# A change to a kernel

A Trainium2 kernel in Tile. Each change is traced through the code before it is run; then its result is given, and at the end why.

## The inputs

From the reference program:

~~~python
D_MODEL = 1024
BATCH = 1
SEQ = 256
DEPTH = 1
HEAD_DIM = 64
ROT_DIM = HEAD_DIM // 4
ROPE_THETA = 500000.0
QBLK = 128
DA_HEADS = 4
DA_V_DIM = 2 * HEAD_DIM
DA_QK_W = DA_HEADS * 2 * HEAD_DIM
DA_V_W = DA_HEADS * DA_V_DIM
DIL_PAIRS = ((128, 1), (512, 4), (2048, 16))
DIL_GROUPS = len(DIL_PAIRS)
DIL_HEADS = 8
DIL_W = DIL_HEADS * HEAD_DIM
IN_COLS = 2 * DA_QK_W + DA_V_W + 3 * DIL_GROUPS * DIL_W + 2 * D_MODEL
N_EXPERTS = 32
TOP_K = 4
D_FF = D_MODEL
SWIGLU_ALPHA = 1.702
SWIGLU_LIMIT = 7.0
MOE_BLK = 128
DN_ALPHA = (2 * DEPTH) ** 0.25
DN_BETA = (8 * DEPTH) ** -0.25
EPS = 1e-5
kernel_name = "hybrid_diffattn_dilated_moe_deepnorm"
_drawn_inputs = setup_inputs
def setup_inputs(seed: int = 0) -> dict:
    key = jax.random.key(seed)
    ks = jax.random.split(key, 24)
    f32 = jnp.float32
    L = DEPTH
    def nrm(k, shape, scale):
        return jax.random.normal(k, shape, f32) * scale
    return {
        "x": nrm(ks[0], (BATCH, SEQ, D_MODEL), 1.0),
        "w_in": nrm(ks[1], (L, D_MODEL, IN_COLS), D_MODEL ** -0.5),
        "b_gate": nrm(ks[2], (L, 2 * D_MODEL), 0.02),
        "lam_q1": nrm(ks[3], (L, HEAD_DIM), 0.1),
        "lam_k1": nrm(ks[4], (L, HEAD_DIM), 0.1),
        "lam_q2": nrm(ks[5], (L, HEAD_DIM), 0.1),
        "lam_k2": nrm(ks[6], (L, HEAD_DIM), 0.1),
        "subln_g": 1.0 + nrm(ks[7], (L, DA_V_DIM), 0.02),
        "w_oa": nrm(ks[8], (L, DA_V_W, D_MODEL), DA_V_W ** -0.5),
        "w_ob": nrm(ks[9], (L, DIL_W, D_MODEL), DIL_W ** -0.5),
        "w_o": nrm(ks[10], (L, D_MODEL, D_MODEL), DN_BETA * D_MODEL ** -0.5),
        "ln1_g": 1.0 + nrm(ks[11], (L, D_MODEL), 0.02),
        "ln1_b": nrm(ks[12], (L, D_MODEL), 0.02),
        "w_router": nrm(ks[13], (L, D_MODEL, N_EXPERTS), D_MODEL ** -0.5),
        "b_router": nrm(ks[14], (L, N_EXPERTS), 0.01),
        "w_gu": nrm(ks[15], (L, N_EXPERTS, D_MODEL, 2 * D_FF), D_MODEL ** -0.5),
        "b_gu": nrm(ks[16], (L, N_EXPERTS, 2 * D_FF), 0.02),
        "w_down": nrm(ks[17], (L, N_EXPERTS, D_FF, D_MODEL), DN_BETA * D_FF ** -0.5),
        "b_down": nrm(ks[18], (L, N_EXPERTS, D_MODEL), 0.02),
        "ln2_g": 1.0 + nrm(ks[19], (L, D_MODEL), 0.02),
        "ln2_b": nrm(ks[20], (L, D_MODEL), 0.02),
    }
def setup_inputs(seed=0):
    import zlib
    import numpy as np
    out = dict(_drawn_inputs(seed))
    spreads = {}
    factors = {'b_gate': 7.744,
     'lam_q1': 4.492,
     'lam_k1': 3.65,
     'lam_q2': 8.0,
     'subln_g': 5.358,
     'b_router': 4.492,
     'b_gu': 8.0,
     'b_down': 6.44,
     'ln2_g': 2.835,
     'ln2_b': 2.949}
    for name, (base, spread) in spreads.items():
        noise = np.random.default_rng([zlib.crc32(name.encode()), seed]).standard_normal(out[name].shape)
        drawn = base * np.exp(spread * noise) if base else spread * noise
        out[name] = __import__('jax').numpy.asarray(drawn.astype(out[name].dtype))
    for name, factor in factors.items():
        out[name] = (out[name] * factor).astype(out[name].dtype)
    return out
~~~

## The kernel

This version passes the check below. Parts that the changes do not touch are left out, as marked.

~~~python
from contextlib import ExitStack
import concourse.bass as bass
import concourse.tile as tile
from concourse import mybir
from concourse._compat import with_exitstack
F32 = mybir.dt.float32
F32R = mybir.dt.float32r
BF = mybir.dt.bfloat16
I32 = mybir.dt.int32
U32 = mybir.dt.uint32
AF = mybir.ActivationFunctionType
OP = mybir.AluOpType
AX = mybir.AxisListType
PSUM = bass.MemoryType.PSUM
T = 256
D = 1024
NE = 32
ALPHA = 2.0 ** 0.25
EPS = 1e-5
LAMBDA_INIT = 0.2
NEG = -1e30
TWO = {6: 2, 12: 3, 18: 4, 24: 5}
SCHED = [(0, 1), (1, 1)]
for _i in range(2, NE):
    SCHED.append((TWO[_i], 2) if _i in TWO else (_i + 4 - sum(p < _i for p in TWO), 1))
NST = 2
LATE = 20
AHEAD, PITCH = 3, 11
PARTS = (1, 4, 7, 8, 9, 11, 12)
FILLS = [(5, 6, 1), (7, 6, 1), (11, 7, 2), (12, 3, 2), (13, 2, 2), (13, 6, 1), (15, 3, 1), (18, 2, 2), (18, 5, 2)]
DIL = [(9, 5, "s00"), (9, 7, "s01"), (10, 0, "n00"), (10, 1, "s10"), (10, 2, "n01"), (10, 3, "s11"), (10, 4, "t0"),
       (10, 5, "n10", "u0"), (10, 6, "s20"), (10, 7, "n11"), (11, 0, "t1"), (11, 1, "u1", "s21"), (11, 2, "n20"),
       (11, 3, "s30"), (11, 4, "n21"), (11, 5, "s31"), (11, 6, "n30"), (11, 7, "n31"), (12, 2, "o0"), (12, 3, "t2"),
       (12, 4, "u2", "o1"), (12, 5, "t3"), (12, 6, "u3", "o2"), (12, 7, "o3")]
ORDER = [list(range(8)) + [8, 10, 9, 11], list(range(12))]
C_ID, C_IO = 0, 128
C_KEY, C_POS, C_CAP, C_IOE, C_FOLD = 256, 288, 320, 352, 384
C_KEYC, C_ECOL, C_NH = 416, 417, 418
NCONST = 419
C_TRI, C_CC, C_SS = 0, 128, 160
NFIRST = 192
@with_exitstack
def layer(ctx: ExitStack, tc: tile.TileContext, x_tok, x_t, wmix, b_gate, lam, subln, ln, lnc, w_r, b_r, *rest):
    nc = tc.nc
    EW, (b_down, consts, first, masks, out) = rest[:12], rest[12:]
    def bcast(ap):
        return bass.AP(tensor=ap.tensor, offset=ap.offset, ap=[[0, 128]] + [list(a) for a in ap.ap])
    cp = ctx.enter_context(tc.tile_pool(name="cp", bufs=1, side="left"))
    ringa = ctx.enter_context(tc.tile_pool(name="ringa", bufs=6, side="left"))
    xp = ctx.enter_context(tc.tile_pool(name="xp", bufs=1, side="right"))
    gp = ctx.enter_context(tc.tile_pool(name="gp", bufs=1, side="right"))
    xt = ringa.tile([128, 8, T], F32, tag="slot", name="xt")
    chunk0 = [ringa.tile([128, 2064], F32, tag="slot", name="w") for _ in range(2)]
    for k0, k1 in ((0, 1), (1, 2), (2, 4), (4, 6), (6, 8)):
        nc.sync.dma_start(xt[:, k0:k1], x_t[:, k0:k1])
        nc.sync.dma_start(chunk0[k0 // 4][:, k0 % 4 * 512:(k0 % 4 + k1 - k0) * 512], wmix[0, :, k0 * 512:k1 * 512])
    x1 = xp.tile([128, 2, D], F32)
    def wchunk(i):
        if i == 0:
            return chunk0
        w = [ringa.tile([128, 2064], F32, tag="slot", name="w") for _ in range(2)]
        for h in range(2):
            nc.sync.dma_start(w[h][:, 0:2048], wmix[i, :, h * 2048:h * 2048 + 2048])
        return w
    wch = {0: wchunk(0), 1: wchunk(1)}
    cst = cp.tile([128, NCONST], F32)
    nc.sync.dma_start(cst, consts)
    ident = cst[:, C_ID:C_ID + 128]
    mhalf = cst[:, C_NH:C_NH + 1]
    lrow = cp.tile([32, 128], F32)
    nc.sync.dma_start(lrow, ln)
    tri = cp.tile([128, 128], BF)
    ones = cp.tile([128, 128], BF)
    man = ctx.enter_context(tc.manual_schedule())
    nc.vector.memset(ones, 1.0)
    mix = ExitStack()
    att = ExitStack()
    mp = mix.enter_context(tc.tile_pool(name="mp", bufs=1, side="right"))
    ws = mix.enter_context(tc.tile_pool(name="ws", bufs=4, side="right"))
    att2 = ExitStack()
    early = ctx.enter_context(tc.tile_pool(name="ringe", bufs=2, side="left"))
    ap = att.enter_context(tc.tile_pool(name="ap", bufs=1, side="left"))
    sc = att2.enter_context(tc.tile_pool(name="sc", bufs=2, side="right"))
    ps1s = ExitStack()
    ps1 = ps1s.enter_context(tc.tile_pool(name="ps1", bufs=1, space=PSUM))
    cs1 = ap.tile([128, NFIRST], F32)
    nc.sync.dma_start(cs1, first)
    msk = ap.tile([128, 896], F32)
    nc.sync.dma_start(msk, masks)
    lamt = ap.tile([128, 4, 64], F32, name="lamt")
    slg = ap.tile([128, 128], F32, name="slg")
    nc.sync.dma_start(lamt.rearrange("p a d -> p (a d)"), bcast(lam))
    nc.sync.dma_start(slg, bcast(subln))
    def small(shape, name):
        return ws.tile(shape, F32, name=name, bufs=1)
    wr = small([128, 8, NE], "wr")
    brow = small([128, NE], "brow")
    csr = small([128, NE], "csr")
    wrg = small([128, 8, NE], "wrg")
    lg = small([128, 2, NE], "lg")
    lts = small([128, 128], "lts")
    eq = small([128, 2, 4, NE], "eq")
    bc = mp.tile([128, D], F32, tag="bc", name="bgate")
    def slots8(names, n):
        return [mp.tile([128, 2064], F32R, tag=f"a{i}", name=x)[:, 0:2048].rearrange("p (k t) -> p k t", k=n)
                for i, x in enumerate(names)]
    xh, xl = slots8(("xh", "xl"), 8)
    def split(h, l, src):
        nc.scalar.copy(h, src)
        nc.vector.tensor_tensor(l, src, h.bitcast(F32), op=OP.subtract)
    warm = ps1.tile([128, 128], F32, tag="s", name="warm", bufs=2)
    for i in range(31):
        nc.tensor.matmul(warm, ones, ones, start=i == 0, stop=i == 30)
    lsum = cp.tile([128, 4], F32)
    waiting = []
    def step(f):
        f()
        for d in waiting:
            d[0] -= 1
        due = [d for d in waiting if d[0] <= 0]
        waiting[:] = [d for d in waiting if d[0] > 0]
        for d in due:
            d[1]()
    def later(delay, f):
        waiting.append([delay, f])
    def drain():
        while waiting:
            waiting.pop(0)[1]()
    CH = [0, 1, 2, 3, 4, 6, 7, 9, 10, 5, 8, 11, 12, 16, 13, 14, 15, 17, 18, 19]
    SEQ = []
    for i in CH:
        SEQ += [(i, k, 0) for k in range(8)] if i < 16 else [(i, k, c) for c in range(2) for k in range(4)]
    parts, made = {}, [0]
    def fresh():
        h = ws.tile([128, 512], F32R, tag="wh", name="wh")
        l = ws.tile([128, 512], F32R, tag="wl", name="wl")
        return h, l
    def ahead(n):
        while made[0] < min(n, len(SEQ)):
            i, k, c = SEQ[made[0]]
            made[0] += 1
            if i == 0:
                split(xh[:, k], xl[:, k], xt[:, k])
            if (i, c) == (19, 0):
                if k % 2 == 0:
                    w3.append(gp.tile([128, 2, 2, 512], F32R, tag=f"g{2 + k // 2}", name="w3"))
                hl = w3[-1][:, k % 2, 0], w3[-1][:, k % 2, 1]
            else:
                hl = fresh()
            if i < 16:
                src = wch[i][k // 4][:, k % 4 * 512:k % 4 * 512 + 512]
            else:
                src = wch[i][c][:, k * 512:k * 512 + 512]
            split(*hl, src)
            parts[i, k, c] = hl
    w3 = []
    def tile_of(x, t):
        return x[..., t * 128:t * 128 + 128]
    def turn_of(x, t):
        return x[:, t:T:2]
    def classes(x):
        return x.rearrange("p (t c i) -> p c i t", t=2, c=4)
    def three(o, ah, al, hl, k, t, first, last, of=tile_of):
        h, l = of(ah[:, k], t), of(al[:, k], t)
        n = 0
        for o in o if isinstance(o, tuple) else (o,):
            cs = slice(n, n + o.shape[1])
            n = cs.stop
            nc.tensor.matmul(o, h, hl[0][:, cs], start=first, stop=False)
            nc.tensor.matmul(o, h, hl[1][:, cs], start=False, stop=False)
            nc.tensor.matmul(o, l, hl[0][:, cs], start=False, stop=last)
    def run(i, k, c, acc, ah, al, ka, first, last, of=tile_of):
        p = CH.index(i)
        s_ = SEQ.index((i, k, c)) % 8
        if s_ == (1 if p else 5) and p + 2 < len(CH):
            wch[CH[p + 2]] = wchunk(CH[p + 2])
        ahead(8 * p + s_ + 1 + AHEAD)
        def f():
            for t in range(2):
                three(acc[t], ah, al, parts[i, k, c], ka, t, first, last, of)
        step(f)
        for hook in hooks.get((p, s_), ()):
            hook()
    hooks = {}
    def at(p, s_, f):
        hooks.setdefault((p, s_), []).append(f)
    def proj(i, of=turn_of):
        acc = [ps1.tile([128, 512], F32, tag="acc", name="acc", bufs=4) for _ in range(2)]
        for k in range(8):
            run(i, k, 0, acc, xh, xl, k, k == 0, k == 7, of)
        return acc
    def proj_qk(i):
        acc = proj(i)
        stage[0] += 1
        q = qs[:, stage[0] % 2]
        for t in range(2):
            nc.scalar.copy(q[:, t], acc[t])
        qv = q.rearrange("p t (h e) -> p t h e", e=64)
        qT = ap.tile([128, 4, T], F32, tag="qkT", name="qT", bufs=6)
        def flip(t):
            p = ps1.tile([128, 4, 128], F32, tag="tp", name="tp", bufs=2)
            for c in range(4):
                nc.tensor.transpose(p[:, c], q[:, t, c * 128:c * 128 + 128], ident)
            nc.vector.tensor_copy(qT[:, :, t * 128:t * 128 + 128], p)
        for t in range(2):
            ra = ap.tile([128, 8, 16], F32, tag="ra", name="ra", bufs=2)
            rb = ap.tile([128, 8, 16], F32, tag="rb", name="rb", bufs=2)
            cc = cs1[:, C_CC + 16 * t:C_CC + 16 * t + 16][:, None, :].to_broadcast([128, 8, 16])
            s0 = cs1[:, C_SS + 16 * t:C_SS + 16 * t + 8][:, None, :].to_broadcast([128, 8, 8])
            s1 = cs1[:, C_SS + 16 * t + 8:C_SS + 16 * t + 16][:, None, :].to_broadcast([128, 8, 8])
            nc.gpsimd.tensor_tensor(ra, qv[:, t, :, 0:16], cc, op=OP.mult)
            nc.gpsimd.tensor_tensor(rb[:, :, 0:8], qv[:, t, :, 8:16], s0, op=OP.mult)
            nc.gpsimd.tensor_tensor(rb[:, :, 8:16], qv[:, t, :, 0:8], s1, op=OP.mult)
            nc.gpsimd.tensor_tensor(qv[:, t, :, 0:16], ra, rb, op=OP.add)
            later(3 + 2 * t, lambda t=t: flip(t))
        return qT
    def proj_v(i):
        acc = proj(i)
        v = vs[:, i > 2]
        for t in range(2):
            nc.scalar.copy(v[:, t], acc[t])
        return v
    def proj_vc(i, g):
        acc = proj(i, tile_of)
        for t in range(2):
            for u in range(2):
                def out(t=t, u=u):
                    nc.scalar.copy(vc[g * 64:g * 64 + 64, 2 * t + u], acc[t][u * 64:u * 64 + 64])
                later(1 + t, out) if t else out()
    def y_tile(i):
        return gp.tile([128, 2, 4, T], F32R, tag=f"g{i}", name=f"y{i}")
    ya, yb = y_tile(0), []
    qs = gp.tile([128, 2, 2, 512], F32, tag="g1", name="qs")
    vs = gp.tile([128, 2, 2, 512], F32, tag="g2", name="vs")
    stage = [0]
    vc = gp.tile([128, 4, 512], F32, tag="g3", name="vc")
    gates = []
    neglam = lsum[:, 3:4]
    def lambdas():
        scr = ap.tile([128, 64], F32, tag="ya", name="scr", bufs=2)
        for j in range(2):
            nc.vector.tensor_tensor_reduce(scr, lamt[:, 2 * j], lamt[:, 2 * j + 1], scale=1.0, scalar=0.0,
                                           op0=OP.mult, op1=OP.add, accum_out=lsum[:, j:j + 1])
        nc.scalar.activation(lsum[:, 0:2], lsum[:, 0:2], AF.Exp)
        nc.vector.tensor_scalar(lsum[:, 2:3], lsum[:, 0:1], lsum[:, 1:2], LAMBDA_INIT, op0=OP.subtract, op1=OP.add)
        nc.vector.tensor_scalar(neglam, lsum[:, 2:3], -1.0, None, op0=OP.mult)
        nc.vector.tensor_scalar(slg, slg, 1.0 - LAMBDA_INIT, None, op0=OP.mult)
        nc.vector.tensor_copy(tri, cs1[:, C_TRI:C_TRI + 128])
    def head(h):
        e = sc.tile([128, 2, 384], F32, tag="e", name="e", bufs=2)
        st = sc.tile([128, 16], F32, tag="st", name="st")
        of, MASK = (slice(0, 128), slice(128, 384)), (msk[:, 256:384], msk[:, 0:256])
        def scores(c):
            s = ps1.tile([128, 384], F32, tag="s", name="s", bufs=2)
            rs = slice(c * 64, c * 64 + 64)
            for t in range(2):
                nc.tensor.matmul(s[:, of[t]], tile_of(qa[rs, h], t), ka[rs, h, 0:128 + 128 * t], start=True, stop=True)
            for t in range(2):
                i = 2 * c + t
                nc.vector.tensor_tensor_reduce(e[:, c, of[t]], s[:, of[t]], MASK[t], scale=1.0, scalar=-3e38,
                                               op0=OP.add, op1=OP.max, accum_out=st[:, i:i + 1])
            nc.vector.tensor_scalar(st[:, 4 + 2 * c:6 + 2 * c], st[:, 2 * c:2 * c + 2], -0.125, None, op0=OP.mult)
            for t in range(2):
                i = 2 * c + t
                nc.scalar.activation(e[:, c, of[t]], e[:, c, of[t]], AF.Exp, bias=st[:, 4 + i:5 + i], scale=0.125,
                                     accum_out=st[:, 8 + i:9 + i])
        def difference():
            nc.vector.reciprocal(st[:, 12:16], st[:, 8:12])
            nc.vector.tensor_scalar(st[:, 14:16], st[:, 14:16], neglam, None, op0=OP.mult)
            for t in range(2):
                nc.vector.tensor_scalar(e[:, 1, of[t]], e[:, 1, of[t]], st[:, 14 + t:15 + t], None, op0=OP.mult)
                nc.vector.scalar_tensor_tensor(e[:, 0, of[t]], e[:, 0, of[t]], st[:, 12 + t:13 + t], e[:, 1, of[t]],
                                               op0=OP.mult, op1=OP.add)
        aT = sc.tile([128, 3, 128], F32, tag="pT", name="aT", bufs=2)
        yn = ap.tile([128, 2, 128], F32, tag="ya", name="yn", bufs=2)
        sq = sc.tile([128, 8], F32, tag="sq", name="sq")
        o = []
        def flip():
            p = ps1.tile([128, 3, 128], F32, tag="tp", name="tp", bufs=2)
            for k in range(3):
                nc.tensor.transpose(p[:, k], e[:, 0, k * 128:k * 128 + 128], ident)
            nc.scalar.copy(aT, p)
        def values():
            o.append(ps1.tile([128, 2, 128], F32, tag="s", name="o", bufs=2))
            for t in range(2):
                for k in range(1 + t):
                    nc.tensor.matmul(o[0][:, t], aT[:, t + k], va[:, k, h * 128:h * 128 + 128], start=k == 0, stop=k == t)
            for t in range(2):
                nc.scalar.activation(yn[:, t], o[0][:, t], AF.Square, accum_out=sq[:, t:t + 1])
        def norm():
            nc.vector.tensor_scalar(sq[:, 2:4], sq[:, 0:2], 1.0 / 128, EPS, op0=OP.mult, op1=OP.add)
            nc.gpsimd.tensor_tensor(sq[:, 4:6], sq[:, 2:4], mhalf.to_broadcast([128, 2]), op=OP.pow)
        def scaled():
            for t in range(2):
                nc.vector.scalar_tensor_tensor(yn[:, t], o[0][:, t], sq[:, 4 + t:5 + t], slg, op0=OP.mult, op1=OP.mult)
        def back():
            p = ps1.tile([128, 2, 128], F32, tag="tp", name="tp", bufs=2)
            for t in range(2):
                nc.tensor.transpose(p[:, t], yn[:, t], ident)
            split(ya[:, 0, h], ya[:, 1, h], p.rearrange("p a b -> p (a b)"))
        scores(0)
        for n, f in zip(PARTS, (lambda: scores(1), difference, flip, values, norm, scaled, back)):
            later(n, f)
    A = (ringa, "slot")
    G = [(gp, f"g{i}") for i in range(4)]
    SLOTS = ["e"] * 2 + ["b"] * 4 + ["c"] * 2 + [G[0], A, A, G[1], A, A, "d1", A, A, G[2], G[3], "d0", "d2"]
    NS = len(SLOTS)
    ITEMS = [(j, c) for j in range(NE) for c in ORDER[j >= LATE]]
    NORM = next(i for i in range(12 * (NE - 4), len(ITEMS)) if i % NS == SLOTS.index(G[0]))
    ITEMS.insert(NORM, "norm")
    chunks, src = {}, {}
    def slot(i, n):
        if i >= NORM + NS:
            i = NORM + 1 + (i - NORM - NS) % (NS - 1)
        s_ = SLOTS[i % NS]
        pool, tag = (rings[s_], "slot") if isinstance(s_, str) else s_
        return pool.tile([128, 2064], F32, tag=tag, name="w")[:, 0:n]
    def sources(j, idx):
        if j < NST:
            return [e[j] for e in EW]
        e = bass.ds(nc.sync.value_load(idx, min_val=0, max_val=NE - 1), 1)
        return [w[e].rearrange("o p f -> (o p) f") for w in EW]
    filled, rings, ring = [0], {"e": early}, ExitStack()
    def pool(name, bufs, side, st=ring):
        return st.enter_context(tc.tile_pool(name=name, bufs=bufs, side=side, reuse_waits="tile"))
    def scores_done():
        att.close()
        rings["b"] = pool("ringb", 4, "left")
    def fill():
# ... lines 330 to 337 left out
        if c == 0:
            src[j] = sources(j, order[0:1, j:j + 1] if j >= NST else None)
        n = 2048 if c else 2064
        w = slot(i, n)
        if j == NE - 1 and c > 9:
            for h in range(2):
                nc.sync.dma_start(w[:, h * 1024:h * 1024 + 1024].rearrange("p (k n) -> p k n", k=4),
                                  src[j][10 + h].rearrange("p (k n) -> p k n", k=4)[:, :, (c - 10) * 256:(c - 9) * 256])
        else:
            nc.sync.dma_start(w, src[j][c])
        chunks[j, c] = w
    at(11, 7, scores_done)
    for p, s_, n in FILLS:
        at(p, s_, lambda n=n: [fill() for _ in range(n)])
    qa = proj_qk(0)
    ka = proj_qk(1)
    at(2, 2, lambdas)
    va = proj_v(2)
    OFE = (slice(0, 256), slice(256, 640))
    def dilated_s(c, t):
        if t == 0:
            dil[c] = (sc.tile([128, 2, 640], F32, tag="e", name="ed", bufs=2),
                      sc.tile([128, 16], F32, tag="std", name="std", bufs=3))
        e, st = dil[c]
        n = 128 + 128 * t
        ss = [ps1.tile([128, n + 128], F32, tag="s", name="s", bufs=2) for _ in range(2)]
        for j in range(2):
            rs = slice(j * 64, j * 64 + 64)
            nc.tensor.matmul(ss[j][:, 0:n], tile_of(qg[0][rs, c], t), kg[0][rs, c, 0:n], start=True, stop=True)
            for g in range(2):
                for q in range(4):
                    nc.tensor.matmul(ss[j][32 * q:32 * q + 32, n + 64 * g:n + 64 * g + 64],
                                     qg[1 + g][rs, c, t * 128 + 32 * q:t * 128 + 32 * q + 32],
                                     classes(kg[1 + g][rs, c])[:, q], start=True, stop=True)
        for j in range(2):
            i = 2 * t + j
            x = e[:, j, OFE[t]]
            nc.vector.tensor_tensor_reduce(x, ss[j], msk[:, 256 + OFE[t].start:256 + OFE[t].stop], scale=1.0, scalar=-3e38,
                                           op0=OP.add, op1=OP.max, accum_out=st[:, i:i + 1])
            nc.vector.tensor_scalar(st[:, 4 + i:5 + i], st[:, i:i + 1], -0.125, None, op0=OP.mult)
            nc.scalar.activation(x, x, AF.Exp, bias=st[:, 4 + i:5 + i], scale=0.125, accum_out=st[:, 8 + i:9 + i])
    def dilated_n(c, t):
        e, st = dil[c]
        nc.vector.reciprocal(st[:, 12 + 2 * t:14 + 2 * t], st[:, 8 + 2 * t:10 + 2 * t])
        for j in range(2):
            nc.vector.tensor_scalar(e[:, j, OFE[t]], e[:, j, OFE[t]], st[:, 12 + 2 * t + j:13 + 2 * t + j], None,
                                    op0=OP.mult)
    def flips(c, js, ks):
        p = ps1.tile([128, len(js), len(ks), 128], F32, tag="tp", name="tp", bufs=2)
        for i, j in enumerate(js):
            for u, k in enumerate(ks):
                nc.tensor.transpose(p[:, i, u], dil[c][0][:, j, k * 128:k * 128 + 128], ident)
        to = dil[c, "T"][:, js[0]:js[-1] + 1, ks[0]:ks[-1] + 1]
        if js == (1,):
            nc.vector.tensor_copy(to, p)
        else:
            nc.scalar.copy(to, p)
    def dilated_t(c):
        dil[c, "T"] = sc.tile([128, 2, 5, 128], F32, tag="pT", name="eT", bufs=2)
        flips(c, (0, 1), (0, 1))
        flips(c, (0,), (2, 3, 4))
    def dilated_u(c):
        flips(c, (1,), (2, 3, 4))
    def dilated_o(c):
        eT = dil[c, "T"]
        if not c:
            yb.append(y_tile(1))
        o = ps1.tile([128, 2, 128], F32, tag="s", name="o", bufs=2)
        cs = [slice(c * 128 + j * 64, c * 128 + j * 64 + 64) for j in range(2)]
        for q in range(4):
            for j in range(2):
                nc.tensor.matmul(o[j * 64:j * 64 + 64, :, 32 * q:32 * q + 32], vc[:, q, cs[j]],
                                 eT[:, j, 1:5:3, 32 * q:32 * q + 32], start=q == 0, stop=False, skip_group_check=True)
        for t, k, m in ((0, 0, 0), (1, 0, 2), (1, 1, 3)):
            for j in range(2):
                nc.tensor.matmul(o[j * 64:j * 64 + 64, t], vg[:, k, cs[j]], eT[:, j, m], start=False, stop=m == 3,
                                 skip_group_check=True)
        split(yb[0][:, 0, c], yb[0][:, 1, c], o.rearrange("p a b -> p (a b)"))
    dilated = {"s": dilated_s, "n": dilated_n, "t": dilated_t, "u": dilated_u, "o": dilated_o}
    lncol = cp.tile([128, 2, 8], F32, name="lncol")
    def inputs():
        nc.sync.dma_start(bc, bcast(b_gate[0:D]))
        nc.sync.dma_start(x1, x_tok)
        nc.sync.dma_start(wr, w_r)
        nc.sync.dma_start(lncol, lnc)
        nc.sync.dma_start(brow, bcast(b_r))
    def router_sums():
        nc.gpsimd.tensor_tensor(wrg, wr, lncol[:, 0][:, :, None].to_broadcast([128, 8, NE]), op=OP.mult)
        p = ps1.tile([2, NE], F32, tag="s", name="gb", bufs=2)
        for k in range(8):
            nc.tensor.matmul(p, lncol[:, :, k], wr[:, k], start=k == 0, stop=k == 7)
        gb = small([2, NE], "gb")
        nc.vector.tensor_copy(gb, p)
        def rows():
            p = ps1.tile([128, 2, NE], F32, tag="s", name="bw", bufs=2)
            for i in range(2):
                nc.tensor.matmul(p[:, i], ident[0:2, i:i + 1].to_broadcast([2, 128]), gb, start=True, stop=True)
            nc.vector.tensor_scalar(csr, p[:, 0], -1.0, None, op0=OP.mult)
            nc.vector.tensor_tensor(brow, brow, p[:, 1], op=OP.add)
        later(2, rows)
    qg, kg, dil = [], [], {}
    for h in range(4):
        later(1 + PITCH * h, lambda h=h: head(h))
    at(6, 2, inputs)
    at(8, 2, router_sums)
    for p, s_, *what in DIL:
        at(p, s_, lambda what=what: [dilated[w[0]](*[int(a) for a in w[1:]]) for w in what])
    for g in range(3):
        qg.append(proj_qk(3 + 3 * g))
        kg.append(proj_qk(4 + 3 * g))
    vg = proj_v(5)
    proj_vc(8, 0)
    def proj_gate(g, bc):
        acc = proj(12 + g)
        if not g:
            gates.extend(gp.tile([128, 4, 512], F32, tag=f"g{i + 2}", name=f"gates{i}") for i in range(2))
        for t in range(2):
            to = acc[t] if g == 1 else gates[t][:, g]
            nc.vector.tensor_tensor(to, acc[t], bc[:, (g % 2) * 512:(g % 2) * 512 + 512], op=OP.add)
            nc.scalar.activation(to, to, AF.Tanh, scale=0.5)
        if g == 1:
            for t in range(2):
                y = gates[t][:, 1]
                nc.vector.scalar_tensor_tensor(y, acc[t], 1.0, y, op0=OP.add, op1=OP.mult)
    def accs():
        a = [[ps1.tile([128, 512], F32, tag="acc", name="acc", bufs=4) for _ in range(2)] for _ in range(2)]
        return [[a[c][t] for c in range(2)] for t in range(2)]
    m = [x.rearrange("p (u k) t -> p u k t", u=2) for x in slots8(("m0", "m1"), 8)]
    def gated(b, c, acc):
        for t in range(2):
            g = gates[t][:, 2 * b + c]
            nc.vector.scalar_tensor_tensor(g, g, 1.0, acc[t][c], op0=OP.add, op1=OP.mult)
        def flip(t):
            p = ps1.tile([128, 4, 128], F32, tag="tp", name="tp", bufs=2)
            for k in range(4):
                nc.tensor.transpose(p[:, k], gates[t][:, 2 + c, k * 128:k * 128 + 128], ident)
            ts = slice(t * 128, t * 128 + 128)
            h = m[c][:, 0, :, ts]
            nc.scalar.activation(h, p, AF.Copy, scale=0.5)
            nc.vector.scalar_tensor_tensor(m[c][:, 1, :, ts], p, 0.5, h.bitcast(F32), op0=OP.mult, op1=OP.subtract)
        if b:
            for t in range(2):
                g = gates[t][:, 2 + c]
                nc.vector.tensor_tensor(g, g, gates[t][:, c], op=OP.add)
                later(2 + t, lambda t=t: flip(t))
    def gated_product(b, yy):
        acc = accs()
        for c in range(2):
            for k in range(4):
                run(16 + b, k, c, [acc[t][c] for t in range(2)], yy[:, 0], yy[:, 1], k, k == 0, k == 3)
            if (b, c) != (0, 1):
                gated(b, c, acc)
            else:
                nc.scalar.copy(gates[0][:, 1], acc[0][1])
                nc.vector.tensor_copy(gates[1][:, 1], acc[1][1])
    proj_vc(11, 1)
    proj_gate(0, bc)
    att2.close()
    rings["c"] = pool("ringc", 2, "left")
    wk0 = pool("wk0", 1, "left")
    bc2 = wk0.tile([128, D], F32, tag="xg0", name="bgate")
    nc.sync.dma_start(bc2, bcast(b_gate[D:]))
    gated_product(0, ya)
    proj_gate(1, bc)
    proj_gate(2, bc2)
    proj_gate(3, bc2)
    gated_product(1, yb[0])
    acc = accs()
    acc[1][1] = acc[1][1][:, 0:256], ps1.tile([128, 256], F32, tag="s", name="acc", bufs=2)
    for c in range(2):
        for k in range(4):
            run(18, k, c, [acc[t][c] for t in range(2)], m[0][:, 0], m[0][:, 1], k, k == 0, False)
    top = cp.tile([128, 2, 8], F32)
    tix = cp.tile([128, 2, 8], U32)
    mkb = cp.tile([128, 2, NE], BF)
    io32 = cst[:, C_IOE:C_IOE + NE]
    rg = cp.tile([128, 4, NE], F32)
    zT0 = mp.tile([128, 2, 4, 128], F32, tag="bc", name="zT0")
    oh0 = wk0.tile([128, 2, 64 * NST], F32, tag="oh", name="oh0")
    mvs = [(cp.tile([128, 2 + t, 6], F32, name=f"bns{t}"),
            cp.tile([128, 5], F32, tag="mv", name="mv", bufs=2)) for t in range(2)]
    def normed(t, c0, c1, o):
        zs = x1[:, t, c0:c1]
        nc.vector.scalar_tensor_tensor(zs, zs, ALPHA, o, op0=OP.mult, op1=OP.add)
        nc.vector.bn_stats(mvs[t][0][:, (c0 + 256) // 512 if c0 < 768 else 2], x1[:, t, c0:c1])
    def norm_end(stt, mv):
        nc.vector.bn_aggr(mv[:, 0:2], stt)
        nc.vector.tensor_scalar(mv[:, 2:3], mv[:, 1:2], EPS, None, op0=OP.add)
        nc.gpsimd.tensor_tensor(mv[:, 3:4], mv[:, 2:3], mhalf, op=OP.pow)
    def norm_shift(mv):
        nc.vector.scalar_tensor_tensor(mv[:, 4:5], mv[:, 0:1], -1.0, mv[:, 3:4], op0=OP.mult, op1=OP.mult)
    def norm_rows(t):
        mv = mvs[t][1]
        for c in range(2):
            z = x1[:, t, c * 512:c * 512 + 512]
            nc.scalar.activation(z, z, AF.Identity, bias=mv[:, 4:5], scale=mv[:, 3:4])
    def flip_rows(t, k0, n, zT):
        p = ps1.tile([128, n, 128], F32, tag="tp", name="tp", bufs=2)
        for k in range(n):
            nc.tensor.transpose(p[:, k], x1[:, t, (k0 + k) * 128:(k0 + k) * 128 + 128], ident)
        nc.scalar.copy(zT, p)
        return zT
    lp = ps1.tile([128, 4, NE], F32, tag="s", name="lp", bufs=2)
    def into(i, l, r, start=False):
        nc.tensor.matmul(lp[:, i], l, r, start=start, stop=True, skip_group_check=True)
    def logits(lt, zT, k0):
        for k in range(zT.shape[1]):
            o = lt[32 * k:32 * k + 32, :]
            nc.tensor.matmul(o, wrg[:, k0 + k], zT[:, k], start=k0 == 0, stop=k0 > 0, skip_group_check=True)
    def logits_end(t, zT=None, k0=8):
        into(t, lts, cst[:, C_FOLD:C_FOLD + NE], t == 0)
        for k in range(k0, 8):
            into(t, zT[:, k], wrg[:, k])
    def top4(t):
        mv = mvs[t][1]
        nc.vector.scalar_tensor_tensor(lg[:, t], csr, mv[:, 0:1], lp[:, t], op0=OP.mult, op1=OP.add)
        nc.vector.scalar_tensor_tensor(lg[:, t], lg[:, t], mv[:, 3:4], brow, op0=OP.mult, op1=OP.add)
        nc.vector.max(top[:, t], lg[:, t])
        nc.vector.max_index(tix[:, t], top[:, t], lg[:, t])
        nc.vector.tensor_tensor(eq[:, t], io32[:, None, :].to_broadcast([128, 4, NE]),
                                tix[:, t, 0:4][:, :, None].to_broadcast([128, 4, NE]), op=OP.is_equal)
        with nc.allow_low_precision("zeros and ones"):
            nc.vector.tensor_reduce(mkb[:, t], eq[:, t].rearrange("p j e -> p e j"), axis=AX.X, op=OP.add)
    def ranks(t):
        if t:
            into(3, ones, mkb[:, 0])
        into(2 + t, tri, mkb[:, t])
    def places(t):
        nc.vector.scalar_tensor_tensor(rg[:, t], lp[:, 2 + t], 1.0, mkb[:, t], op0=OP.add, op1=OP.mult)
        nc.vector.tensor_tensor(oh0[:, t].rearrange("p (j i) -> p j i", j=NST),
                                cst[:, C_IO:C_IO + 64][:, None, :].to_broadcast([128, NST, 64]),
                                rg[:, t, 0:NST][:, :, None].to_broadcast([128, NST, 64]), op=OP.is_equal)
    def first_rows(t, ks):
        for k in ks:
            nc.tensor.matmul(xg0p[k % 4][:, k // 4], x1[:, t, k * 128:k * 128 + 128], oh0[:, t],
                             start=t == 0 and k < 4, stop=t == 1, skip_group_check=True)
    def first_out(k):
        g, b = lncol[:, 0, k:k + 1], lncol[:, 1, k:k + 1]
        if k % 2:
            nc.scalar.activation(xg0[:, k], xg0p[k % 4][:, k // 4], AF.Identity, bias=b, scale=g)
        else:
            nc.vector.tensor_scalar(xg0[:, k], xg0p[k % 4][:, k // 4], g, b, op0=OP.mult, op1=OP.add)
    assert not waiting
    ahead(len(SEQ))
    def w_o(t, c, ks, h=None):
        for k in ks:
            hl = parts[19, k, c]
            o = acc[t][c]
            if h is not None:
                o, hl = o[h], [x[:, h * 256:h * 256 + 256] for x in hl]
            three(o, m[1][:, 0], m[1][:, 1], hl, k, t, False, k == 3)
    zT1 = wk0.tile([128, 8, 128], F32, tag="xg0", name="zT1")
# ... lines 590 to 599 left out
    lt = ps1.tile([128, 128], F32, tag="acc", name="lt", bufs=4)
# ... lines 601 to 603 left out
    logits(lt, zT0[:, 1], 4)
    nc.scalar.copy(lts, lt)
    w_o(1, 1, range(2), 0)
    logits_end(0)
# ... lines 608 to 612 left out
    lt = ps1.tile([128, 128], F32, tag="acc", name="lt", bufs=4)
# ... lines 614 to 620 left out
    logits(lt, zT1[:, 4:6], 4)
    nc.scalar.copy(lts, lt)
    normed(1, 768, 1024, acc[1][1][1])
    norm_end(*mvs[1])
    flip_rows(1, 6, 2, zT1[:, 6:8])
    xg0p = [ps1.tile([128, 2, 128], F32, tag="acc", name="xgp0", bufs=4) for _ in range(4)]
# ... lines 627 to 634 left out
    xg0 = wk0.tile([128, 8, 64 * NST], F32, tag="xg0", name="xg0")
# ... lines 636 to 638 left out
    def second_rows(k):
        first_rows(1, [k])
        first_out(k)
# ... lines 642 to 646 left out
    def spread(which, i):
        p = ps1.tile([128, 512], F32, tag="tp", name="lnp", bufs=2)
        for q in range(4):
            r = 16 * which + 4 * i + q
            nc.tensor.matmul(p[:, q * 128:q * 128 + 128], ident[0:32, r:r + 1].to_broadcast([32, 128]), lrow,
                             start=True, stop=True)
        return p
    def norm_spread():
        w = chunks["norm"]
        for i in range(4):
            later(3 + 3 * i, lambda i=i: nc.scalar.copy(w[:, i * 512:i * 512 + 512], spread(1, i)))
    def onehot(rank, oh):
        for t in range(2):
            nc.vector.tensor_scalar(oh[:, t], cst[:, C_IO:C_IO + 64], rank[t], None, op0=OP.is_equal)
    def weighted(rank, gate):
        og = wk.tile([128, 2, 128], F32, tag="og", name="og")
        for t in range(2):
            nc.vector.tensor_scalar(og[:, t], cst[:, C_IO:C_IO + 128], rank[t], gate[t], op0=OP.is_equal, op1=OP.mult)
        ogT = wk.tile([128, 2, 128], F32, tag="ogT", name="ogT", bufs=2)
        def flip():
            p = ps1.tile([128, 2, 128], F32, tag="tp", name="ogp", bufs=2)
            for t in range(2):
                nc.tensor.transpose(p[:, t], og[:, t], ident)
            nc.scalar.copy(ogT, p)
        later(2, flip)
        return ogT
    xgs = [(wk0, "xg0"), (wk, "xg")]
    def gather(oh, n):
        xgs.append(xgs.pop(0))
        xg = xgs[-1][0].tile([128, 8, 128], F32, tag=xgs[-1][1], name="xg")
        def half(k):
            p = ps1.tile([128, 4, 128], F32, tag="tp", name="xgp", bufs=2)
            for i in range(4):
                for t in range(2):
                    nc.tensor.matmul(p[:, i, 0:n], x1[:, t, (k + i) * 128:(k + i) * 128 + 128], oh[:, t, 0:n],
                                     start=t == 0, stop=t == 1)
            nc.vector.tensor_copy(xg[:, k:k + 4, 0:n], p[:, :, 0:n])
        later(1, lambda: half(0))
        later(2, lambda: half(4))
        return xg
    def bias_of(w):
        bias = cp.tile([128, 16], F32, tag="bgu", name="bgu", bufs=3)
        nc.gpsimd.tensor_copy(bias, w[:, 2048:2064])
        return bias
    def expert_in(ws_, xg, b, n, done, between=None):
        g = ps1.tile([128, 512], F32, tag="s", name="gu", bufs=2)
        def pair(k):
            for u in range(2):
                o = k % 2 * 1024 + u * 512
                nc.tensor.matmul(g[u * 64:u * 64 + 64, :], xg[:, k, b * 64:b * 64 + 64], ws_(4 * n + k // 2)[:, o:o + 512],
                                 start=k == 0, stop=k == 7)
        for k in range(8):
            step(lambda: pair(k))
            if done and k % 2:
                done()
            if between and 0 < k < 5:
                between(k + 3)
        return g
    def expert_in_end(bias, g, n, act, delay):
        bias = bias[:, 8 * n:8 * n + 8].rearrange("p (c u) -> p c u", u=2)
        gt = wk.tile([128, 512], F32, tag="gt", name="gt", bufs=2)
        nc.scalar.copy(gt, g)
        def flip():
            p = ps1.tile([128, 4, 2, 64], F32, tag="tp", name="gup", bufs=2)
            for c in range(4):
                nc.tensor.transpose(p[:, c].rearrange("p u s -> p (u s)"), gt[:, c * 128:c * 128 + 128], ident)
            h = wk.tile([128, 4, 2, 64], F32, tag="h", name="h")
            a = act[:, 4 * n:4 * n + 4]
            nc.vector.tensor_tensor(h, p, bias[:, :, :, None].to_broadcast([128, 4, 2, 64]), op=OP.add)
            nc.vector.tensor_scalar(h[:, :, 0], h[:, :, 0], 7.0, None, op0=OP.min)
            nc.scalar.activation(a, h[:, :, 0], AF.Sigmoid, scale=1.702)
            nc.vector.tensor_scalar(h[:, :, 1], h[:, :, 1], 7.0, -7.0, op0=OP.min, op1=OP.max)
            nc.vector.tensor_tensor(a, a, h[:, :, 0], op=OP.mult)
            nc.vector.scalar_tensor_tensor(a, h[:, :, 1], 1.0, a, op0=OP.add, op1=OP.mult)
        if delay:
            later(delay, flip)
        else:
            flip()
    def back(d, ogT, n, cs, ended=None, delay=2):
        dn = wk.tile([128, 512], F32, tag="gt", name="ds_", bufs=2)
        nc.scalar.copy(dn[:, cs], d[:, cs])
        def add():
            for t in range(2):
                add_to_y(ogT[:, t], dn[:, cs], t, n, cs)
                if ended:
                    ended(t, n, cs)
        later(delay, add)
    def expert_out(ws_, act, ogT, done, late, last=False):
        d = [None, None]
        def pair(c, k):
            n = c // 2 - 4
            for u in range(2):
                o = (k % 4 + u) * 512
                nc.tensor.matmul(d[n][u * 64:u * 64 + 64, :], act[:, k + u], ws_(c)[:, o:o + 512],
                                 start=k == 0, stop=k == 6)
        def quarter(c, k, cs):
            for u in range(2):
                o = (k + u) * 256
                nc.tensor.matmul(d[1][u * 64:u * 64 + 64, cs], act[:, k + u], ws_(c)[:, o:o + 256],
                                 start=k == 0, stop=k == 6, skip_group_check=True)
        for c in ORDER[late][8:]:
            n, h = divmod(c - 8, 2)
            if h == 0 or last and n:
                d[n] = ps1.tile([128, 512], F32, tag="s", name="dn", bufs=2)
            if last and n:
                cs = slice(h * 256, h * 256 + 256)
                for k in range(0, 8, 2):
                    step(lambda: quarter(c, k, cs))
                back(d[n], ogT, n, cs, last_norm, 4 - 2 * h)
                continue
            for k in (4 * h, 4 * h + 2):
                step(lambda: pair(c, k))
            if done:
                done()
            if h:
                back(d[n], ogT, n, slice(0, 512), last_norm if last else None)
    y = [[ps1.tile([128, 512], F32, tag="acc", name="y", bufs=4) for _ in range(2)] for _ in range(2)]
    touched = set()
    def add_to_y(lhs, rhs, t, n, cs=slice(0, 512)):
        nc.tensor.matmul(y[t][n][:, cs], lhs, rhs, start=(t, n) not in touched, stop=False, skip_group_check=True)
        touched.add((t, n))
    def cols(a, k, j):
        return [a[:, k + t, j:j + 1] for t in range(2)]
    def rank(j, b):
        if b == 0:
            return cols(rgs, 0, j)
        r = cp.tile([128, 2], F32, tag="rk", name="rk", bufs=4)
        nc.vector.tensor_scalar(r, rgs[:, 0:2, j], 64.0 * b, None, op0=OP.subtract)
        return [r[:, t:t + 1] for t in range(2)]
    key = cp.tile([128, NE], F32)
    col = cp.tile([NE, 4], F32)
    cmp = cp.tile([NE, NE], F32)
    perm = cp.tile([NE, NE], F32)
    oc = cp.tile([128, 2, NE], F32)
    order = cp.tile([128, NE], I32)
    gw = cp.tile([128, 2, 4], F32)
    gs = cp.tile([128, 8], F32)
    rgT = cp.tile([NE, 4, 128], F32)
    rgs = cp.tile([128, 4, NE], F32)
    cap = cst[:, C_CAP:C_CAP + NE]
    cums = cp.tile([128, 2, 1 + NE], F32)
    cum = cums[:, 1]
    nov = cp.tile([128, 1], I32)
    cnt = cp.tile([128, 1], F32)
    def sort_a():
        p = ps1.tile([128, 2, NE], F32, tag="tp", name="cn", bufs=2)
        nc.tensor.matmul(p[:, 0], ones, mkb[:, 0], start=True, stop=False)
        nc.tensor.matmul(p[:, 0], ones, mkb[:, 1], start=False, stop=True)
        nc.tensor.matmul(p[0:NE, 1, 0:1], mkb[:, 0], ones[:, 0:1], start=True, stop=False)
        nc.tensor.matmul(p[0:NE, 1, 0:1], mkb[:, 1], ones[:, 0:1], start=False, stop=True)
        nc.vector.scalar_tensor_tensor(key, p[:, 0], 32.0, cst[:, C_KEY:C_KEY + NE], op0=OP.mult, op1=OP.add)
        nc.vector.tensor_copy(col[:, 3:4], p[0:NE, 1, 0:1])
        nc.vector.tensor_scalar(col[:, 0:1], col[:, 3:4], 32.0, cst[0:NE, C_KEYC:C_KEYC + 1], op0=OP.mult, op1=OP.add)
        nc.vector.tensor_scalar(cmp, key[0:NE], col[:, 0:1], None, op0=OP.is_gt)
        nc.vector.tensor_reduce(col[:, 1:2], cmp, axis=AX.X, op=OP.add)
        nc.vector.tensor_scalar(perm, cst[0:NE, C_POS:C_POS + NE], col[:, 1:2], None, op0=OP.is_equal)
    def sort_b():
        p = ps1.tile([128, 2, NE], F32, tag="tp", name="po", bufs=2)
        nc.tensor.matmul(p[:, 0], cst[0:NE, C_ECOL:C_ECOL + 1].to_broadcast([NE, 128]), perm, start=True, stop=True)
        nc.tensor.matmul(p[:, 1], col[:, 3:4].to_broadcast([NE, 128]), perm, start=True, stop=True)
        nc.vector.tensor_copy(oc, p)
        nc.vector.tensor_copy(order, oc[:, 0])
    def gates_of_four():
        nc.vector.tensor_scalar(gs[:, 0:2], top[:, :, 0], -1.0, None, op0=OP.mult)
        for t in range(2):
            nc.scalar.activation(gw[:, t], top[:, t, 0:4], AF.Exp, bias=gs[:, t:t + 1], accum_out=gs[:, 2 + t:3 + t])
        nc.vector.reciprocal(gs[:, 4:6], gs[:, 2:4])
        for t in range(2):
            nc.vector.tensor_scalar(gw[:, t], gw[:, t], gs[:, 4 + t:5 + t], None, op0=OP.mult)
            nc.vector.tensor_tensor(eq[:, t], eq[:, t], gw[:, t][:, :, None].to_broadcast([128, 4, NE]), op=OP.mult)
            nc.vector.tensor_reduce(rg[:, 2 + t], eq[:, t].rearrange("p j e -> p e j"), axis=AX.X, op=OP.add)
    def sort_c():
        p = ps1.tile([NE, 4, 128], F32, tag="tp", name="prt", bufs=2)
        for j in range(4):
            nc.tensor.transpose(p[:, j], rg[:, j], ident)
        nc.vector.tensor_copy(rgT, p)
    def sort_d():
        p = ps1.tile([128, 4, NE], F32, tag="tp", name="prs", bufs=2)
        for j in range(4):
            nc.tensor.matmul(p[:, j], rgT[:, j], perm, start=True, stop=True)
        nc.vector.tensor_copy(rgs, p)
    def scale_rows():
        def part(c, i):
            p = spread(0, 2 * i + c)
            for t in range(2):
                z = x1[:, t, c * 512:c * 512 + 512]
                nc.vector.tensor_tensor(z, z, p, op=(OP.mult, OP.add)[i])
        for c in range(2):
            for i in range(2):
                later(9 + 4 * c + 2 * i, lambda c=c, i=i: part(c, i))
    def overflow():
        ov = wk.tile([128, 4, NE], F32, tag="h", name="ov")
# ... lines 839 to 852 left out
    while filled[0] < NS:
        fill()
    later(3, sort_a)
    later(1, gates_of_four)
    later(6, sort_b)
    later(7, sort_c)
    later(8, sort_d)
    scale_rows()
    later(8, overflow)
    blocks = [(j, b) for j, (_, nb) in enumerate(SCHED) for b in range(nb)]
    place = {(j, 0): (xg0, j) for j in range(NST)}
    def prepare(j):
        for b in range(SCHED[j][1]):
            if (j, b) not in place:
                i = blocks.index((j, b))
                two = blocks[i:i + 2]
                oh = wk0.tile([128, 2, 128], F32, tag="oh", name="oh")
                for i, jb in enumerate(two):
                    onehot(rank(*jb), oh[:, :, i * 64:i * 64 + 64])
                xg = gather(oh, 64 * len(two))
                for i, jb in enumerate(two):
                    place[jb] = (xg, i)
    def residual():
        aid = wk0.tile([128, 128], F32, tag="oh", name="aid")
        nc.vector.tensor_scalar(aid, ident, ALPHA, None, op0=OP.mult)
        for t in range(2):
            for n in range(2):
                later(2 + 2 * t + n, lambda t=t, n=n: (add_to_y(rgT[:, 2 + t], bdn[:, n * 512:n * 512 + 512], t, n),
                                           add_to_y(aid, x1[:, t, n * 512:n * 512 + 512], t, n)))
    stt = [cp.tile([128, 3, 6], F32, tag="bns2", name="bns2", bufs=2) for _ in range(2)]
    mv = [cp.tile([128, 5], F32, tag="mv", name="mv", bufs=2) for _ in range(2)]
    def last_norm(t, n, cs):
        i = n + cs.start // 256
        nc.vector.bn_stats(stt[t][:, i], y[t][n][:, cs])
        if i == 2:
            norm_end(stt[t], mv[t])
            if t == 0:
                nc.gpsimd.tensor_scalar(mv[0][:, 4:5], mv[0][:, 0:1], mv[0][:, 3:4], -1.0, op0=OP.mult, op1=OP.mult)
    for j, (_, nb) in enumerate(SCHED):
        late = j >= LATE
        def of_j(c):
            return chunks[j, c]
        acts = [wk.tile([128, 8, 64], F32, tag="act", name="act", bufs=2) for _ in range(nb)]
# ... lines 896 to 899 left out
        for n in range(2):
            for b in range(nb):
                done = fill if b == nb - 1 else None
                g = expert_in(of_j, *place[j, b], n, done, second_rows if j + n == 0 else None)
                expert_in_end(bias, g, n, acts[b], 0 if j == NE - 1 else 1 if late else 2)
                if n == 0:
                    ogTs.append(weighted(rank(j, b), cols(rgs, 2, j)))
            if n == 0 and j == 0:
                bdn = wk.tile([NE, D], F32, tag="xg", name="bdn")
                nc.sync.dma_start(bdn, b_down)
            if n == 0 and j == 1:
                residual()
            if n == 1 and j + 1 < NE:
                prepare(j + 1)
        for b in range(nb):
            expert_out(of_j, acts[b], ogTs[b], fill if b == nb - 1 else None, late, j == NE - 1)
    drain()
    lnt = chunks["norm"]
    n_over = nc.values_load(nov[0:1, 0:1], min_val=0, max_val=48)
    with tc.If(n_over > 0):
        with tc.For_i(0, n_over, 1):
            sel = wk.tile([128, 3, NE], F32, tag="og", name="sel")
            val = cp.tile([128, 8], F32, tag="val", name="val")
            ei = cp.tile([128, 1], I32, tag="ei", name="ei")
# ... lines 924 to 936 left out
            for c in range(12):
                n = 2048 if c else 2064
                w12.append(slot(9 + c, n))
                nc.sync.dma_start(w12[c], sr[c])
            oh = wk0.tile([128, 2, 128], F32, tag="oh", name="oh")
# ... lines 942 to 946 left out
            act = wk.tile([128, 8, 64], F32, tag="act", name="act", bufs=2)
# ... lines 948 to 956 left out
    def out_piece(t, c0, c1):
        nc.sync.dma_start(out[t, :, c0:c1], x1[:, t, c0:c1])
# ... lines 959 to 984 left out
    def half(w):
        return w.reshape(4, 128, 2, 512).transpose(1, 2, 0, 3).reshape(1, 128, 4096)
# ... lines 987 to 1040 left out
_ARGS = ["x_tok", "x_t", "wmix", "b_gate", "lam", "subln", "ln", "lnc", "w_r", "b_r"] + [
    f"wg{c}" for c in range(8)] + [f"wd{c}" for c in range(4)] + ["b_down", "consts", "first", "masks"]
def kernel(**inputs):
# ... lines 1044 to 1049 left out
    for name in _ARGS:
        a = np.ascontiguousarray(laid[name])
        arrays[f"in_{name}_dram"] = a
        args.append(nc.dram_tensor(f"in_{name}_dram", a.shape, mybir.dt.from_np(a.dtype), kind="ExternalInput").ap())
    args.append(nc.dram_tensor("out_0_dram", (2, 128, D), F32, kind="ExternalOutput").ap())
# ... lines 1055 to 1062 left out
~~~

## The check

Each version is built for the chip and then run in the instruction-level simulator with its race detector on. The run must end, and the outputs must be finite and agree with the reference within bounds. A version can fail by a data race, a semaphore race, a deadlock, NaN or inf, wrong values, a read of memory that it has not written, or a refusal by the build. The simulator fills memory that was never written with NaN and refuses most reads of bytes that still belong to an earlier tile. Tile gives a tile its slot at its first write; tiles of one tag take their slots in the order in which the code first writes them, while other ready work may be reordered; a deadlock over slots is found when the kernel is built. The race detector takes semaphore waits and drains, with what follows from them, as order. Queue order serves between TensorE's matmuls and transposes, except in the row-tile case below; on another engine it does not order a compute instruction's write after an earlier compute instruction's read, whatever the distance. It also counts as data races, when nothing orders them, two engines on one PSUM bank and 32-partition quadrant, reads included; two matmuls from different row tiles of one tiling mode into one bank and quadrant; and two Pool instructions in which different Q7 cores both read or both write the same 16 partitions, the cores being counted from each operand's start partition. A wait on an engine's compute instruction covers its earlier compute instructions. Most reads of SBUF or PSUM bytes last written under another tensor's name are refused, padding included.

## Change 1, to the kernel above

~~~diff
--- before.py
+++ after.py
@@ -25,13 +25,11 @@
     SCHED.append((TWO[_i], 2) if _i in TWO else (_i + 4 - sum(p < _i for p in TWO), 1))
 NST = 2
 LATE = 20
-AHEAD, PITCH = 3, 11
-PARTS = (1, 4, 7, 8, 9, 11, 12)
+AHEAD, PITCH = 3, 12
+PARTS = (2, 5, 8, 9, 10, 12, 13)
 FILLS = [(5, 6, 1), (7, 6, 1), (11, 7, 2), (12, 3, 2), (13, 2, 2), (13, 6, 1), (15, 3, 1), (18, 2, 2), (18, 5, 2)]
-DIL = [(9, 5, "s00"), (9, 7, "s01"), (10, 0, "n00"), (10, 1, "s10"), (10, 2, "n01"), (10, 3, "s11"), (10, 4, "t0"),
-       (10, 5, "n10", "u0"), (10, 6, "s20"), (10, 7, "n11"), (11, 0, "t1"), (11, 1, "u1", "s21"), (11, 2, "n20"),
-       (11, 3, "s30"), (11, 4, "n21"), (11, 5, "s31"), (11, 6, "n30"), (11, 7, "n31"), (12, 2, "o0"), (12, 3, "t2"),
-       (12, 4, "u2", "o1"), (12, 5, "t3"), (12, 6, "u3", "o2"), (12, 7, "o3")]
+DIL = """77 s00; 79 n00 s01; 81 n01; 82 s10; 83 t0; 84 n10 u0 s11; 86 n11 s20; 88 t1 n20 s21; 89 u1; 90 n21 s30;
+    92 n30 s31; 94 n31; 98 o0; 99 t2; 100 u2 o1; 101 t3; 102 u3 o2; 103 o3"""
 ORDER = [list(range(8)) + [8, 10, 9, 11], list(range(12))]
 C_ID, C_IO = 0, 128
 C_KEY, C_POS, C_CAP, C_IOE, C_FOLD = 256, 288, 320, 352, 384
@@ -225,8 +223,12 @@
         for t in range(2):
             for u in range(2):
                 def out(t=t, u=u):
-                    nc.scalar.copy(vc[g * 64:g * 64 + 64, 2 * t + u], acc[t][u * 64:u * 64 + 64])
-                later(1 + t, out) if t else out()
+                    copy = nc.vector.tensor_copy if g and t else nc.scalar.copy
+                    copy(vc[g * 64:g * 64 + 64, 2 * t + u], acc[t][u * 64:u * 64 + 64])
+                if g or t + u == 0:
+                    out()
+                else:
+                    later(4 * t + 2 * u, out)
     def y_tile(i):
         return gp.tile([128, 2, 4, T], F32R, tag=f"g{i}", name=f"y{i}")
     ya, yb = y_tile(0), []
@@ -440,8 +442,9 @@
         later(1 + PITCH * h, lambda h=h: head(h))
     at(6, 2, inputs)
     at(8, 2, router_sums)
-    for p, s_, *what in DIL:
-        at(p, s_, lambda what=what: [dilated[w[0]](*[int(a) for a in w[1:]]) for w in what])
+    for one in DIL.split(";"):
+        i, *what = one.split()
+        at(int(i) // 8, int(i) % 8, lambda what=what: [dilated[w[0]](*[int(a) for a in w[1:]]) for w in what])
     for g in range(3):
         qg.append(proj_qk(3 + 3 * g))
         kg.append(proj_qk(4 + 3 * g))
~~~

### Trace

1. Hunks in order.
   - Constants: `PITCH` 11→12; `PARTS` becomes (2, 5, 8, 9, 10, 12, 13). This moves the parts of `head`: tags "e", "st", "pT", "ya", "sq", and PSUM "s" and "tp".
   - `DIL` becomes a string of step numbers. It touches tags "e", "std", "pT", "s", "tp" and, through `y_tile(1)`, "g1", and reads `qg`, `kg`, `vg`, `vc`.
   - `proj_vc`: for g=0 one copy is immediate and three are delayed. For g=1 all are immediate, with t=1 on VectorE. It touches PSUM "acc" and `vc` (tag g3).
   - The `DIL` loop parses the string and calls `at(int(i) // 8, int(i) % 8, ...)`.

2. Parsing. `DIL.split(";")` leaves pieces such as "\n    92 n30 s31". `one.split()` drops the newline and blanks, giving i="92", what=["n30","s31"]. `w[0]` is the kind and the remaining characters are integers. "77" gives (9,5), "98" gives (12,2), "103" gives (12,7). `what=what` binds each list. The name `i` is now a string in `layer`, but the printed nested functions that use `i` bind it themselves (`slot(i, n)`, `ahead`, `scores`, `prepare`). Lines of `fill` are left out. The old loop bound `p`, `s_`, `what`; the FILLS loop still binds `p` and `s_`. All 24 old items are present: s and n for four c and two t, and t, u, o for four c. Closed.

3. Clock. `run` is called once per (p, s_), so step number is 8p+s_. `step` issues f, then decrements `waiting`, then runs what is due; hooks follow. Heads are registered after `proj_v(2)`, so after step 23; `later(1 + PITCH * h, ...)` gives 24, 36, 48, 60. Head 0 parts run at 26, 29, 32, 33, 34, 36, 37; head 3 at 62, 65, 68, 69, 70, 72, 73.

4. Does a head overrun PSUM tag "s" (2 slots)? Head 0: scores(0) takes slot a at 24, scores(1) b at 26, `o` a at 33. At step 36, `head(1)` stands earlier in `waiting` than `scaled`, so its scores(0) is first: it takes b, whose reader ran at 26. `scaled` then reads a at 36. Head 1's scores(1) takes a at 38, after that read was issued. Middle: the same with 12 added. Last: head 3 has a at 60 and b at 62; `router_sums` at (8,2)=66 and `rows` at 68 each take a slot, read at once; `o` at 69 is read until 72. The next user is s00 at 77. Absolute slot letters may differ, but the order of release is this one. Closed by `later(n, f)` with scaled at 12 and scores(1) of the next head at 14.

5. SBUF rings of a head. "e": head 2 writes at 48 the slot of head 0, last read by `flip` at 32. "pT": written at +8, read at +9. "ya": written at +9, read by `back` at +13; the slot returns two heads later. "st" ends at +5, "sq" at +12. `neglam` and `slg` come from `lambdas` at (2,2)=18, before `difference` at 29. Closed.

6. `qkT` has six slots and eight tiles. `qg[2]` (chunk 9, p=7) takes the slot of `qa`. Its first write is `flip(0)` at 63+3=66. The last read of `qa` and `ka` is head 3's scores(1), now at 60+2=62. `kg[2]` follows at 71+3=74. Would a longer pitch have crossed? The margin is four steps, so no build-time slot cycle arises here.

7. When are the dilated inputs ready? `kg[2]` flips run at 74 and 76; s00 is at 77 and `classes(kg[...])` spans both tiles, so both are issued. At 77, `kg.append` of the third has happened, since p=8 ended at 71. `vg` and `vc` are used only from 98; `proj_v(5)` ended at 79.

8. Rings by the new order. Items: 77 s00; 79 n00 s01; 81 n01; 82 s10; 83 t0; 84 n10 u0 s11; 86 n11 s20; 88 t1 n20 s21; 89 u1; 90 n21 s30; 92 n30 s31; 94 n31.
   - n00 comes before s01 now. It reads `st[:, 8:10]`, written by s00's Exp; s01 writes other columns. Data order holds.
   - "e" (2): s20 at 86 takes e0, last read by u0 at 84. s30 at 90 takes e1, last read by u1 at 89.
   - Each t follows both n: t0 at 83 after 79 and 81; t1 at 88 after 84 and 86; t2 at 99 after 88 and 90; t3 at 101 after 92 and 94.
   - "std" (3): s30 takes st0, last read by n01 at 81.
   - "pT" (2): t2 at 99 takes eT0, read by o0 at 98; t3 at 101 takes eT1, read by o1 in "100 u2 o1". u2 precedes o2, and u3 (102) precedes o3 (103).
   - "s": each `dilated_s` writes two tiles and reads both in the same call, so no tile stays open. "tp" tiles are filled and read within one call.

9. Pool closings. `scores_done` at (11,7)=95 closes `ap` (qkT, msk). The last `dilated_s` is s31 at 92, earlier than the old 93. `att2.close()` follows `proj_gate(0, bc)`; o3 at 103 is inside it. The gates in g2 and g3 are first written after step 103's hooks, so `vg` and `vc` have had their last reads issued. Closed.

10. `proj_vc(8, 0)`, p=10, ends at 87. The immediate copy is (0,0). `later(4 * t + 2 * u, out)` gives delays 2, 4, 6, so 89, 91, 93. The "acc" tag has 4 slots: p=9, p=10, p=11 (slots of p=9), p=12 (slots of p=10). The first write by p=12 is at 96, after the last delayed read at 93. At 88..95 matmuls write the slots of p=9, whose copies were issued after 79. Default arguments `t=t, u=u` bind each copy, and `acc` belongs to this call. Closed.

11. `proj_vc(11, 1)` ends at 95: four immediate copies, with (1,0) and (1,1) on VectorE. Is the new operand legal? The source is fp32 PSUM `acc[1][u*64:u*64+64]`, the output fp32 SBUF `vc[64:128]`, start partitions 0 or 64. The Trainium skill's PSUM page lets VectorE read PSUM at element alignment. There is one tensor input, so the two-SBUF-input quadrant hang does not apply. Moving start 0 to 64 by a VectorE copy: the Trainium skill states no ban; ScalarE's copy made the same shift, which proves nothing for VectorE, so a small doubt remains.

12. Is there a bank conflict between the two engines? The Trainium skill's PSUM page says two engines on one bank and quadrant collide, reads included. t=0 (ScalarE) and t=1 (VectorE) are separate "acc" tiles, so separate banks; within t=1 both copies are on VectorE. The `vc` writes go to distinct indices 2t+u. o0 at 98 reads `vc[:, q, cs[j]]` on all 128 partitions, both halves issued by 95; the tile dependencies put semaphores from both engines before it.

13. Engine cycle? Every slot's last reader is issued before the next first write in code order, as steps 4 to 10 show, so waits point only backwards. `assert not waiting` is not endangered by the changed delays: the last ends at 93, the head parts at 73.

14. Weighing. No slot, order or bank fault was found. The riskiest new access is the VectorE copy from PSUM partitions 0–63 to `vc[64:128]`, closed by its single fp32 PSUM input and the separate acc tile for t=1. The closest slot reuse is "e" at 90 after u1 at 89, in code order. The forecast is a pass, with slight doubt on left-out lines.

Verdict before the run: it passes the check (chance of passing: 88 in 100).

### Result

The version passed the check.

## Why change 1 passed

A near version read memory that it had not written, or went out of bounds:

~~~text
RuntimeError: Attempt to read data for sbuf tensor vc_166 (id: 34) accessed memory that's partially uninitialized
~~~

From that version to this one:

~~~diff
--- before.py
+++ after.py
@@ -224,6 +224,10 @@
             for u in range(2):
                 def out(t=t, u=u):
-                    nc.scalar.copy(vc[g * 64:g * 64 + 64, 2 * t + u], acc[t][u * 64:u * 64 + 64])
-                later(4 * t + 2 * u, out) if t + u else out()
+                    copy = nc.vector.tensor_copy if g and t else nc.scalar.copy
+                    copy(vc[g * 64:g * 64 + 64, 2 * t + u], acc[t][u * 64:u * 64 + 64])
+                if g or t + u == 0:
+                    out()
+                else:
+                    later(4 * t + 2 * u, out)
     def y_tile(i):
         return gp.tile([128, 2, 4, T], F32R, tag=f"g{i}", name=f"y{i}")
~~~

The risk is `vc` being read before it is full. Index `2 * t + u` selects the block, and `g` selects partitions 0–63 or 64–127. `dilated_o(0)` ("98 o0") loops over `q` and feeds `vc[:, q, cs[j]]`, all 128 partitions, to the PE.

`proj_vc(11, 1)` returns after step 95. In the near version, `later(4 * t + 2 * u, out) if t + u else out()` also delays the `g=1` copies: index 1 comes at 97, index 2 at 99 and index 3 at 101. At 98, partitions 64–127 of indices 2 and 3 are therefore still unwritten. The message, "sbuf tensor vc_166 ... partially uninitialized", fits; it names no reader, but in the printed code only `dilated_o` reads `vc`, and `o0` is its first call.

Here `if g or t + u == 0: out()` issues all four `g=1` copies after 95. The `g=0` delays, counted from 87, end at 93. So both halves precede `o0` in code order, and Tile's dependencies do the rest. The kernel before used `later(1 + t, out)`, whose `t=1` copies ran at 97, one step ahead.

The rule comes from the code and the message: Tile orders a read only after writes already traced, and most reads of unwritten bytes are refused.

The trace in hindsight. The forecast was right. Step 12 decided it: "both halves issued by 95" before o0 at 98; step 10 gives 89, 91 and 93 for the first half. Step 2 is false in "All 24 old items are present": the old `DIL` has 24 tuples holding 28 items (8 s, 8 n, 4 each of t, u, o); all 28 are in the string, so its conclusion holds. Step 2 also touched `fill`, partly left out. Step 14 is false in calling "e" at 90 the closest slot reuse: "pT" at 99 follows `o0` at 98 just as closely, and the gates take g2 and g3 right after `o3` reads `vg` and `vc` at 103; all are in code order, so its forecast stands. The pass settles step 11's doubt about the VectorE copy into partitions 64–127 for the check; on a chip it is not run.

To carry over. When copies into a shared tile are deferred by a step count, compute the issue step of every copy for every call, the last call included, and compare it with the first step that reads the whole tile.
